# A change to a kernel

A Trainium2 kernel in raw Bass. Each change is traced through the code before it is run; then its result is given, and at the end why.

## The inputs

From the reference program:

~~~python
D_MODEL = 1024
BATCH = 1
SEQ = 256
DEPTH = 2
DEC_BATCH = 8
DEC_SEQ = 8
PAST_LEN = 1024
PAGE_SIZE = 128
N_EVEN = (DEPTH + 1) // 2
N_ODD = DEPTH // 2
H_A = 8
DK_A = 32
DV_A = 64
QK_A = H_A * 2 * DK_A
W_A = H_A * DV_A
A_COLS = 2 * QK_A + W_A
H_B = 8
N_B = 64
W_B = H_B * N_B
LORA_W = 64
LORA_A = 64
LORA_G = 128
B_COLS = 3 * W_B + LORA_W + LORA_A + LORA_G
IN_COLS_EVEN = A_COLS + B_COLS
MIX_EVEN = W_A + W_B
CHUNK = 128
G_C = 8
E_C = 2 * D_MODEL
CG = E_C // G_C
D_FF = 2816
N_EXPERTS = 8
TOP_K = 2
D_FF_E = 1408
Q_BLOCK = 128
RMS_EPS = 1e-6
LN_EPS = 1e-5
LNX_EPS = 64e-5
NEG_INF = -1e30
kernel_name = 'hybrid_diffattn_rwkv7_gmlp_moe_step'
~~~

The reference program's inputs, by name, type and shape:

~~~text
x_prompt: float32 [1, 256, 1024]
x_sample: float32 [8, 8, 1024]
cache_k: float32 [1, 80, 128, 8, 64]
cache_v: float32 [1, 80, 128, 8, 64]
state_wkv: float32 [1, 8, 8, 64, 64]
state_shift: float32 [1, 8, 1792]
page_table: int32 [8, 8]
c_prompt: float32 [1, 1024]
c_sample: float32 [8, 1024]
w_mod: float32 [2, 1024, 6144]
b_mod: float32 [2, 6144]
norm1_g: float32 [2, 1024]
norm2_g: float32 [2, 1024]
final_g: float32 [1024]
w_in_e: float32 [1, 1024, 3328]
w_out_e: float32 [1, 1024, 1024]
lam_q1: float32 [1, 32]
lam_k1: float32 [1, 32]
lam_q2: float32 [1, 32]
lam_k2: float32 [1, 32]
subln_g: float32 [1, 64]
mu_b: float32 [1, 1792]
w0: float32 [1, 512]
w_up: float32 [1, 64, 512]
a0: float32 [1, 512]
a_up: float32 [1, 64, 512]
g_up: float32 [1, 128, 512]
k_k: float32 [1, 512]
k_a: float32 [1, 512]
r_k: float32 [1, 8, 64]
lnx_g: float32 [1, 512]
lnx_b: float32 [1, 512]
w_in_o: float32 [1, 1024, 4096]
lnv_g: float32 [1, 2048]
lnv_b: float32 [1, 2048]
w_s: float32 [1, 8, 128, 128]
b_s: float32 [1, 8, 128]
w_out_o: float32 [1, 2048, 1024]
ffn_gate: float32 [1, 1024, 2816]
ffn_up: float32 [1, 1024, 2816]
ffn_down: float32 [1, 2816, 1024]
router_w: float32 [1, 1024, 8]
router_b: float32 [1, 8]
exp_gate: float32 [1, 8, 1024, 1408]
exp_up: float32 [1, 8, 1024, 1408]
exp_down: float32 [1, 8, 1408, 1024]
~~~

## The kernel

This version passes the check below. Parts that the changes do not touch are left out, as marked.

~~~python
import math
from contextlib import ExitStack
import concourse.bass as bass
import numpy as np
from concourse import mybir
F32 = mybir.dt.float32
F32R = mybir.dt.float32r
I32 = mybir.dt.int32
ALU = mybir.AluOpType
ACT = mybir.ActivationFunctionType
AX = mybir.AxisListType
ds = bass.ds
P = 128
D = 1024
KT = D // P
TP, NB, DS = 256, 8, 8
TS = NB * DS
T = TP + TS
NC_ = 1 + NB
PAST, PAGE = 1024, 128
NPG = PAST // PAGE
N_POOL = 80
H = 8
DK, DV = 32, 64
EC, GC, CHUNK = 2048, 8, 128
DFF, DFE, NE = 2816, 1408, 8
FT, FE = DFF // P, DFE // P
RING = 4
SLOT = 22 * P
CAP = 128
LAM_INIT = 0.8 - 0.6 * math.exp(0.0)
KAPPA = math.exp(-0.5)
SCALE = DK ** -0.5
# ... lines 34 to 42 stand in the diff
    IN_ORDER += [("mod", 0, _k), ("in", _k + 3)]
IN_ORDER += [("in", 7), ("in", 8)]
for _k in range(4):
    IN_ORDER += [("mod", 1, _k), ("in", _k + 9)]
N_IN_E, N_OUT_E, N_GU, N_DN = 13, 4, FT, 8
N_IN_O, N_OUT_O, N_EXP = 16, 8, 12
G_MOD0 = 0
G_IN_E = G_MOD0 + N_MOD_A
G_MOD1 = G_IN_E + N_IN_E
G_OUT_E = G_MOD1 + N_MOD_B
G_GU = G_OUT_E + N_OUT_E
G_DN = G_GU + N_GU + N_MOD_GU
G_IN_O = G_DN + N_DN
# ... lines 56 to 62 stand in the diff
    GU_ORDER += [("gu", _c), ("mod", FIRST_GU + _i, 0), ("gu", _c + 1), ("mod", FIRST_GU + _i, 1), ("gu", _c + 2),
                 ("mod", FIRST_GU + _i, 2), ("mod", FIRST_GU + _i, 3), ("gu", _c + 3)]
GU_ORDER += [("gu", _c) for _c in range(4 * UNITS_GU, N_GU)]
G_IN.update({item: G_GU + n for n, item in enumerate(GU_ORDER)})
DONE0 = RING
READ0 = 2
S_IN_E = 0
S_GU = S_IN_E + N_IN_E
S_DN = S_GU + N_GU
S_IN_O = S_DN + N_DN
S_OUT_O = S_IN_O + N_IN_O
S_EXP = S_OUT_O + N_OUT_O
N_ED = 4
N_EG = N_EXP - N_ED
FCOL = DFE // 4
class Steps:
    def __init__(self, sem, names, base=0):
        self.sem, self.names, self.base = sem, names, base
    def at(self, name, turn=0):
        return turn * len(self.names) + (self.base + self.names.index(name) + 1)
def by_four(eng, n, body):
    full = n // RING
    if full > 1:
        with eng.Fori(0, full) as i:
            for k in range(RING):
                body(i * RING + k, k, i)
    elif full:
        for k in range(RING):
            body(k, k, 0)
    for k in range(n % RING):
        body(full * RING + k, k, full)
def const_columns():
    p = np.arange(P)[:, None]
    f = np.arange(P)[None, :]
    c = {}
    c["ident"] = (p == f)
    c["block64"] = (p // 64 == f // 64)
    g = np.arange(RC)[None, :]
    r = p % RC
    c["ident32"] = (r == g)
# ... lines 103 to 149 left out
def program(nc, ctx, a, o):
# ... lines 151 to 269 left out
    silu_ready, modrow_ready, mod_turned, mod_ready = (
        sem("silu_ready"), sem("modrow_ready"), sem("mod_turned"), sem("mod_ready"))
# ... lines 272 to 278 left out
    def mod_turn(pe, unit, bank=5):
        pe.wait_ge(modrow_ready, unit + 1)
        for hh in range(2):
            mm = nc.tensor.transpose(ps[:, bank, (2 + hh) * P:(3 + hh) * P], modrow[:, hh * P:hh * P + P], ident)
        mm.then_inc(mod_turned, 1)
    def mod_row(act, unit, bank=5, read=None):
        act.wait_ge(mod_ready, unit + 1)
        nc.scalar.activation(modrow[:, :], ps[:, bank, 0:2 * P], ACT.Copy
                             ).then_inc(chunk_read if read is None else read, 4)
        act.drain().then_inc(modrow_ready, 1)
    def mod_sums(pe, g0, u, unit, bank=5):
        pe.wait_ge(silu_ready, 1)
        pe.wait_ge(mod_ready, unit + 1)
        for k in range(4):
            wait_weights(pe, g0, k, u)
            if k == 0:
                pe.wait_ge(chunk_read, RING * u + (g0 + READ0))
            mod_products(slot_view(g0, k, 2, D), k, bank)
    def mod_tensor(pe, g0, u, unit):
        mod_sums(pe, g0, u, unit)
        mod_turn(pe, unit)
    def mod_scalar(act, g0, u, unit, bank=5):
        act.wait_ge(chunk_done, RING * u + (g0 + RING + DONE0))
        mod_row(act, unit, bank)
    def mod_vector(dve, unit, bank=5):
        dve.wait_ge(mod_turned, unit + 1)
        flat = modT[:, :, :, :].rearrange("p l m c -> p (l m) c")
        fb = bmod[:, :, :].rearrange("p l m -> p (l m)")
        for hh in range(2):
            for c in range(4):
                m = 8 * unit + (hh + 2 * c)
                last = nc.vector.tensor_scalar(
                    flat[:, ds(m, 1), :], ps[:, bank:bank + 1, (2 + hh) * P + 32 * c:(2 + hh) * P + 32 * c + NC_],
                    fb[:, ds(m, 1)], None, ALU.add)
        last.then_inc(mod_ready, 1)
    h_ready, x_ready = sem("h_ready"), sem("x_ready")
    def norm_gain(dve, n, layer, sc, mod_count):
        dve.wait_ge(mod_ready, mod_count + 1)
# ... lines 317 to 339 left out
    def mod_chunk(pe, u, k, bank=6):
        if k == 0:
            pe.wait_ge(mod_ready, u + 2 + 1)
# ... lines 343 to 347 left out
    def in_e_tensor(pe):
# ... lines 349 to 364 left out
        for c in range(1, N_IN_E):
# ... lines 366 to 370 left out
            for q in range(KT):
                if q == 2 and c in MOD_TURNS:
                    mod_turn(pe, MOD_TURNS[c], 6)
                if q == 2 and c == 7:
                    pe.wait_ge(mod_ready, 2 + 1 + 1)
# ... lines 376 to 461 left out
    def residual_vector(dve, g0, n_chunks, tiles, gate_layer, gate, nm, before=None):
# ... lines 463 to 659 left out
    def in_e_vector(dve):
# ... lines 661 to 663 left out
        for c in range(1, N_IN_E):
# ... lines 665 to 669 left out
            if c in MOD_TURNS:
                mod_vector(dve, MOD_TURNS[c], 6)
# ... lines 672 to 1047 left out
        dve.drain()
        nc.vector.tensor_copy(shift_out[:, m:m + 2, :], pb[:, :, TP - 1:T:DS])
        nc.vector.tensor_tensor(diff[:, :, 1:T], pb[:, :, 0:T - 1], pb[:, :, 1:T], ALU.subtract)
        nc.vector.tensor_scalar(diff[:, :, 0:1], pb[:, :, 0:1], -1.0, None, ALU.mult)
        dve.drain()
        nc.vector.tensor_tensor(diff[:, :, TP:T:DS], shift_in[:, m:m + 2, :], pb[:, :, TP:T:DS],
                                ALU.subtract)
        dve.drain()
        for x in range(2):
            last = nc.vector.scalar_tensor_tensor(pb[:, x, :], diff[:, x, :], mu[:, m + x:m + x + 1],
                                                  pb[:, x, :], ALU.mult, ALU.add)
        if c == N_IN_E - 1:
            last.then_inc(shift_done, 1)
    shift_stored = sem("shift_rows_stored")
    rp = {n: sem("rwkv_" + n) for n in ("gates", "lora", "sig", "kk_sq", "kk_sum", "kk_root",
                                        "kk_scale", "kk_cast", "kk_read", "prep")}
    def rwkv_loads(pool):
        pool.wait_ge(sa_pe[0].sem, sa_pe[0].at("O", NB // 2 - 1))
        pool.wait_ge(kv_stored, 32)
        for dst, src in ((waup, a["wa_up"]), (gup, a["g_up"]), (scan_keep, a["scan_keep"]),
                         (S9[:, 1:9, :], a["s_init"])):
            pool.dma_start(dst, src).then_inc(rwkv_in, 16)
        pool.wait_ge(sa_pe[1].sem, sa_pe[1].at("O", NB // 2 - 1))
        nc.gpsimd.memset(QB[:, :, :], 0.0).then_inc(r_zero, 1)
    def rwkv_gates_scalar(act):
        act.wait_ge(shift_done, 1)
        nc.scalar.activation(xb[0:64, 12, :], xb[0:64, 12, :], ACT.Tanh)
        nc.scalar.activation(xb[:, 13, :], xb[:, 13, :], ACT.Sigmoid).then_inc(rp["gates"], 1)
    def rwkv_prep_scalar(act):
        act.drain()
        nc.scalar.activation(sub_sq[:, :, :], mixT[:, 0:4, :], ACT.Square).then_inc(sub["sq"], 1)
        act.wait_ge(rp["lora"], 1)
        act.wait_ge(kv_stored, 32)
        for j in range(4):
            nc.scalar.activation(cumprev[:, j, :], ps[:, j, 0:T], ACT.Sigmoid, bias=w0c[:, j:j + 1])
        for j in range(4):
            last = nc.scalar.activation(aval[:, j, :], ps[:, 4 + j, 0:T], ACT.Sigmoid,
                                        bias=a0c[:, j:j + 1])
        last.then_inc(rp["sig"], 1)
        act.wait_ge(rp["kk_sum"], 1)
# ... lines 1088 to 1101 stand in the diff
            nc.tensor.matmul(ps[:, j, 0:T], waup[0:64, j * P:j * P + P], xb[0:64, 12, :],
                             start=True, stop=True)
        for j in range(4):
            mm = nc.tensor.matmul(ps[:, 4 + j, 0:T], waup[64:P, j * P:j * P + P], xb[64:P, 12, :],
                                  start=True, stop=True)
        mm.then_inc(rp["lora"], 1)
        pe.wait_ge(rp["kk_sq"], 1)
        pe.wait_ge(rp["sig"], 1)
# ... lines 1110 to 1122 stand in the diff
        for j in range(4):
            nc.vector.tensor_scalar(kk[:, j, :], xk[:, j, :], kkc[:, j:j + 1], None, ALU.mult)
        dve.drain()
        nc.vector.tensor_tensor(tmpR[:, :, :], kk[:, :, :], kk[:, :, :], ALU.mult
                                ).then_inc(rp["kk_sq"], 1)
        nc.vector.memset(S9[:, 0, :], 0.0)
        dve.wait_ge(rp["sig"], 1)
        flat = "p j t -> p (j t)"
        for j in range(4):
            nc.vector.tensor_scalar(kmod[:, j, :], aval[:, j, :], 1.0, kac[:, j:j + 1],
                                    ALU.subtract, ALU.mult)
        dve.wait_ge(rp["kk_root"], 1)
        nc.vector.tensor_scalar(kk_rows, kk_rows, 1e-12, None, ALU.max)
        dve.drain()
        nc.vector.reciprocal(kk_rows, kk_rows).then_inc(rp["kk_scale"], 1)
        dve.wait_ge(sub["sum"], 1)
        nc.vector.tensor_scalar(sub_rows, ps[:, 4, 0:T], 1.0 / DV, RMS_EPS, ALU.mult,
                                ALU.add).then_inc(sub["var"], 1)
        nc.vector.tensor_tensor_scan(cum[:, :, :].rearrange(flat), scan_keep,
                                     cumprev[:, :, :].rearrange(flat), 0.0, ALU.mult, ALU.add)
        dve.drain()
        nc.vector.tensor_tensor(cumprev[:, :, :], cum[:, :, :], cumprev[:, :, :], ALU.subtract)
        nc.vector.scalar_tensor_tensor(kmod[:, :, :].rearrange(flat), kmod[:, :, :].rearrange(flat),
                                       1.0, xk[:, :, :].rearrange(flat), ALU.add, ALU.mult)
        dve.wait_ge(sub["root"], 1)
        nc.vector.reciprocal(sub_rows, sub_rows).then_inc(sub["scale"], 1)
        dve.wait_ge(rp["kk_cast"], 1)
        nc.vector.tensor_tensor(kk[:, :, :], kk[:, :, :], ps[:, 0:4, 0:T], ALU.mult
                                ).then_inc(rp["kk_read"], 1)
        dve.drain()
        nc.vector.scalar_tensor_tensor(nb[:, :, :].rearrange(flat), kk[:, :, :].rearrange(flat),
                                       -1.0, aval[:, :, :].rearrange(flat), ALU.mult, ALU.mult)
        dve.wait_ge(sub["cast"], 1)
        nc.vector.tensor_tensor(mixT[:, 0:4, :], mixT[:, 0:4, :], ps[:, 0:4, 0:T], ALU.mult
                                ).then_inc(sub["done"], 1)
# ... lines 1158 to 1174 stand in the diff
    def both(*names):
        return [f"{x}{h}" for x in names for h in range(2)]
    def tile_steps(part):
        pe = both("l1", "l2", "l4") + ["x"]
        pe += both("s6") if part else both("l8", "s6", "s7", "s8")
        pe += ["yr", "wc0", "wc1"] + (["as0", "wc2", "as1", "wc3"] if part else ["as0", "as1"])
        pe += ["as2", "as3"] if part else ["as2", "as3", "y"]
        dve = both("c1") + ["m"] + both("g2") + ["nq"] + both("g4")
        dve += ([] if part else both("g8")) + both("uw") + ["rw"] + [f"s{n}" for n in range(4)] + ["yt"]
        act = ["tokv", "xq", "qb", "xv", "tokb"] + (["masked"] if part else both("z", "e"))
        act += ["y0"] + [f"ac{p}" for p in range(len(PAIRS[part]))]
        return pe, dve, act
    r_pe, r_dve, r_act = sem("rtile_pe"), sem("rtile_dve"), sem("rtile_act")
    r_first, r_masked = sem("rtile_first_products"), sem("rtile_masked")
    r_zero = sem("rtile_diagonals_cleared")
    r_turn, r_prod, r_exps = sem("rtile_turned"), sem("rtile_products"), sem("rtile_exponentials")
    rpe, rdve, ract = [], [], []
    for part, _ in TILES:
        for steps, s_, names in zip((rpe, rdve, ract), (r_pe, r_dve, r_act), tile_steps(part)):
            base = steps[-1].base + len(steps[-1].names) if steps else 0
            steps.append(Steps(s_, names, base))
    HEADS = "p (h k) s -> p h k s"
    def inside(bank, n):
        return ps[:, bank, 0:4 * n * RC].rearrange("p (k x s) -> p k x s", x=n, s=RC)
    y_rw = ps[:, 4:6, :].rearrange("p b (k x t) -> p (b k) x t", x=2, t=P)
    with_rq = ps[:, 0:4, P:3 * P].rearrange("p b (k x s) -> p b k x s", x=2, s=RC)
    def heads4(m, h):
        return m[:, 4 * h:4 * h + 4]
    def tile_views(t):
        part, i = TILES[t]
        if part == 0:
            return (lambda x: x[:, :, i * P:i * P + P], lambda x: x, lambda x: x, P)
        four = "p j (b s) -> p j b s"
        return (lambda x: x[:, :, TP:T].rearrange(four, s=DS),
                lambda x: x.rearrange("p j (b s) -> p j b s", s=2 * DS)[:, :, :, 0:DS],
                lambda x: x[:, :, 0:TS].rearrange(four, s=DS), TS)
    def exps_scalar(t):
        col, stg, comp, n = tile_views(t)
        for dst, src, s_ in ((ex1, cum, -KAPPA), (ex2, cum, KAPPA), (ex3, cumprev, -KAPPA)):
            last = nc.scalar.activation(comp(dst), col(src), ACT.Exp, scale=s_)
# ... lines 1215 to 1248 left out
    def rtile_vector(dve, t):
# ... lines 1250 to 1266 left out
        if t:
            mod_vector(dve, MOD_TILE[t - 1] + 2, 6)
# ... lines 1269 to 1345 left out
    def rtile_scalar(act, t):
# ... lines 1347 to 1364 left out
            act.wait_ge(r_prod, t + 1)
            exps_scalar(t + 1)
        act.wait_ge(r_turn, 4 * t + 3)
        nc.scalar.activation(tokK, ps[:, 2, :], ACT.Copy)
        act.wait_ge(r_turn, 4 * t + 4)
        nc.scalar.activation(tokB, ps[:, 3, :], ACT.Copy).then_inc(r_act, 1)
        if part:
            act.drain()
            for dst, tok in ((tokBm, tokB), (tokKm, tokK)):
                for x in range(2):
                    last = nc.scalar.activation(dst[x], tok, ACT.Identity,
                                                scale=cst["evenodd"][:, x:x + 1])
            last.then_inc(r_act, 1)
        else:
            for s_, m, b in (("s6", Z, 0), ("s7", EZ, 4)):
                for h in range(2):
                    act.wait_ge(r_pe, P_.at(f"{s_}{h}"))
                    nc.scalar.activation(heads4(m, h).rearrange("p k t -> p (k t)"), ps[:, b + h, :],
                                         ACT.Copy).then_inc(r_act, 1)
        act.wait_ge(r_dve, D_.at("rw"))
        nc.scalar.activation(Y0, y_rw[:, :, 0, :], ACT.Copy).then_inc(r_act, 1)
        for p in range(len(PAIRS[part])):
            b = 0 if p % 2 else 2
            act.wait_ge(r_pe, P_.at(f"wc{p}"))
            if p >= 2:
                act.wait_ge(r_dve, D_.at(f"s{p - 2}"))
            nc.scalar.activation(AC[p % 2].rearrange("p (y z) n -> p y (z n)", y=2), ps[:, b:b + 2, :],
                                 ACT.Copy).then_inc(r_act, 1)
            if p == 1:
                mod_scalar(act, G_MOD1, MOD_TILE[t], MOD_TILE[t] + 2)
    def turn_tensor(bank, src):
        for j in range(4):
            last = nc.tensor.transpose(ps[:, bank, j * P:j * P + P], src[:, j, :], ident)
        last.then_inc(r_turn, 1)
    BLOCKS = [(k, slice(RC * c, RC * c + RC), c) for k in range(4) for c in range(4)]
    def first_products(pe, t, which):
        if which == "b":
            pe.wait_ge(r_prod, t + 1)
            if t:
                pe.wait_ge(r_act, ract[t - 1].at("ac3" if TILES[t - 1][0] else "ac1"))
# ... lines 1405 to 1411 stand in the diff
                hh = slice(64 * h, 64 * h + 64)
                lhsT, bank = (stB, h) if which == "b" else (stK, 2 + h)
                last = nc.tensor.matmul(
                    ps[r, bank, P + 64 * k:P + 64 * k + 64].rearrange("p (x s) -> p x s", s=RC),
                    lhsT[hh, k, cols], st[hh, 0:2, k * P + RC * c:k * P + RC * c + RC],
                    start=True, stop=True)
        last.then_inc(r_first, 1)
    def rtile_tensor(pe, t):
        part = TILES[t][0]
        col, _, _, _ = tile_views(t)
        D_, A_, P_ = rdve[t], ract[t], rpe[t]
        C = n_chunks(part)
        width = P // C
        mm_ = nc.tensor.matmul
        end = MOD_TILE[t - 1] if t else None
        def level(h, n, products):
            for k in range(4):
                at = n * RC * k
                for lhs, r0, r1, x in products:
                    for c in range(4):
                        r, g = slice(RC * c, RC * c + RC), 4 * h + k
                        w = (r1 - r0) * RC
                        last = mm_(ps[r, 4 + h, at + x * RC:at + x * RC + w], PM[r, g, lhs, :],
                                   PM[r, g, r0:r1, :].rearrange("p a s -> p (a s)"),
                                   start=True, stop=True)
            last.then_inc(r_pe, 1)
        def wide(h, bank, lhsT, rhs):
            for k, r, c in BLOCKS:
                g = 4 * h + k
                last = mm_(ps[r, bank + h, k * P:k * P + P], lhsT[r, g, :], rhs[r, g, :],
                           start=True, stop=True)
            last.then_inc(r_pe, 1)
        pe.wait_ge(r_masked, t + 1)
        for h in range(2):
            level(h, 1, ((1, 0, 1, 0),))
        if end is not None:
            mod_turn(pe, end + 2, 6)
        for h in range(2):
            pe.wait_ge(r_dve, D_.at(f"c1{h}"))
            level(h, 3, ((1, 0, 1, 0), (0, 1, 3, 1)))
# ... lines 1452 to 1454 left out
        if end is not None:
            pe.wait_ge(mod_ready, end + 2 + 2)
# ... lines 1457 to 1534 left out
            for j in range(4):
                for q in (0, 64):
                    h = slice(q, q + 64)
                    c = slice(j * P + width * cc, j * P + width * cc + width)
                    last = mm_(ps[h, 7, c], S_[h, 64 * j:64 * j + 64],
                               RW[h, j, width * cc:width * cc + width], start=True, stop=True)
            return last
        pe.wait_ge(r_act, A_.at("masked" if part else "tokb"))
        pair_products(0)
        pair_products(1)
        pe.wait_ge(r_dve, D_.at("rw"))
        pe.wait_ge(r_act, A_.at("y0"))
        mod_sums(pe, G_MOD1, MOD_TILE[t], MOD_TILE[t] + 2)
        for p in range(4 if part else 0):
            for cc in PAIRS[1][p]:
                last = state_outputs(cc, S9[:, cc + 1, :])
            pe.wait_ge(r_act, A_.at(f"ac{p}"))
            if p:
                pe.wait_ge(r_dve, D_.at(f"s{p - 1}"))
            for y, cc in enumerate(PAIRS[1][p]):
                change = state_change(p, y, S9[:, cc + 1, :], 256 * y)
            change.then_inc(r_pe, 1)
            if p + 2 < 4:
                pair_products(p + 2)
        for cc in range(0 if part else 4):
            pe.wait_ge(r_act, A_.at(f"ac{cc // 2}"))
            if cc:
                pe.wait_ge(r_dve, D_.at(f"s{cc - 1}"))
            S_ = Sodd[:, 0, :] if cc % 2 else S9[:, 0, :]
            state_change(cc // 2, cc % 2, S_, 0).then_inc(r_pe, 1)
            last = state_outputs(cc, S_)
            if cc == 3:
                last.then_inc(r_pe, 1)
            if cc in (1, 2):
                first_products(pe, t + 1, "bk"[cc - 1])
    po = {n: sem("rwkv_post_" + n) for n in ("rk", "rk_sum", "bonus", "g", "g_read", "mean", "cent",
                                             "sq", "sum", "var", "root", "scale", "cast")}
    def rwkv_post_scalar(act):
        act.wait_ge(po["cent"], 1)
        nc.scalar.activation(post_sq[:, :, :], yT, ACT.Square).then_inc(po["sq"], 1)
        act.wait_ge(po["g"], 1)
# ... lines 1576 to 1582 stand in the diff
            mm = nc.tensor.matmul(ps[:, j, 0:T], block64, yT[:, j, :], start=True, stop=True)
        mm.then_inc(po["mean"], 1)
        pe.wait_ge(po["rk"], 1)
        for j in range(4):
            mm = nc.tensor.matmul(ps[:, 4 + j, 0:T], block64, post_rk[:, j, :], start=True,
                                  stop=True)
        mm.then_inc(po["rk_sum"], 1)
        pe.wait_ge(po["cent"], 1)
        for j in range(4):
            mm = nc.tensor.matmul(ps[:, j, 0:T], gup[:, j * P:j * P + P], xb[:, 13, :], start=True,
                                  stop=True)
        mm.then_inc(po["g"], 1)
# ... lines 1595 to 1607 stand in the diff
        dve.drain()
        for j in range(4):
            last = nc.vector.tensor_scalar(post_rk[:, j, :], post_rk[:, j, :], rkc[:, j:j + 1],
                                           None, ALU.mult)
        last.then_inc(po["rk"], 1)
        dve.wait_ge(po["mean"], 1)
        nc.vector.scalar_tensor_tensor(yT, ps[:, 0:4, 0:T], -1.0 / 64, yT, ALU.mult, ALU.add
                                       ).then_inc(po["cent"], 1)
        dve.wait_ge(po["rk_sum"], 1)
        nc.vector.tensor_tensor(bonus[:, :, :], ps[:, 4:8, 0:T], xv, ALU.mult
                                ).then_inc(po["bonus"], 1)
# ... lines 1619 to 1625 stand in the diff
        dve.wait_ge(po["cast"], 1)
        nc.vector.tensor_tensor(yT, yT, ps[:, 4:8, 0:T], ALU.mult)
        dve.drain()
        for j in range(4):
            nc.vector.tensor_scalar(yT[:, j, :], yT[:, j, :], lgc[:, j:j + 1], lbc[:, j:j + 1],
                                    ALU.mult, ALU.add)
        dve.drain()
# ... lines 1633 to 1639 stand in the diff
            rtile_scalar(act, t)
        rwkv_post_scalar(act)
    def rwkv_vector(dve):
        rwkv_prep_vector(dve)
        for t in range(3):
            rtile_vector(dve, t)
        rwkv_post_vector(dve)
    def rwkv_tensor(pe):
        rwkv_prep_tensor(pe)
        for which in "bk":
            first_products(pe, 0, which)
        for t in range(3):
            rtile_tensor(pe, t)
        rwkv_post_tensor(pe)
    sgate = [arena[:, at_sgate + x * T:at_sgate + x * T + T] for x in range(2)]
    htmp = arena[:, at_htmp:at_htmp + 2 * T].rearrange("p (a t) -> p a t", t=T)
    hid_act, hid_ready = sem("gate_silu"), sem("hidden_ready")
    gu_read, gu_mod_read = sem("gu_read"), sem("gu_mod_read")
    def gu_bank(c):
        return 2 * (c % 2)
    def gu_weights(c):
        return ring[:, G_IN["gu", c] % RING, 0:KT * 2 * P].rearrange("p (k n) -> p k n", n=P)
    def gu_hi(act, c):
        in_landed(act, ("gu", c))
        if c < 2:
            act.wait_ge(chunk_done, c + (G_GU - 1 + DONE0))
        else:
            in_done(act, ("gu", c - 2))
        act_copy(parts(S_GU, c, 2 * KT, P)[0], gu_weights(c)).then_inc(hi_ready, 1)
    def gu_lo(dve, c):
        dve.wait_ge(hi_ready, c + (S_GU + 1))
        hi, lo = parts(S_GU, c, 2 * KT, P)
        nc.vector.tensor_tensor(lo, gu_weights(c), hi.bitcast(F32), ALU.subtract).then_inc(lo_ready, 1)
    def gu_tensor(pe):
        tile_wait = norm_tile_wait(norms[1])
        for c in range(N_GU):
            pe.wait_ge(lo_ready, c + (S_GU + 1))
            if c < 2:
                wait_psum(pe, G_GU, c)
            else:
# ... lines 1680 to 1689 left out
            if c < 4 * UNITS_GU:
                if c % 4 == 3:
                    mod_turn(pe, FIRST_GU + 2 + c // 4)
                else:
                    mod_chunk(pe, FIRST_GU + c // 4, c % 4, 5)
                if c % 4 == 2:
                    mod_chunk(pe, FIRST_GU + c // 4, 3, 5)
# ... lines 1697 to 1700 left out
    def gu_scalar(act):
        for c in range(N_GU):
# ... lines 1703 to 1706 left out
            if c < 4 * UNITS_GU and c % 4 == 3:
                in_done(act, ("mod", FIRST_GU + c // 4, 3))
                mod_row(act, FIRST_GU + 2 + c // 4, 5, gu_mod_read)
# ... lines 1710 to 1712 left out
    def gu_vector(dve):
        dve.drain().then_inc(hid_ready, 2)
        dve.wait_ge(lo_ready, S_GU + 1)
        for c in range(N_GU):
            if c % 4 == 0 and 0 < c <= 4 * UNITS_GU:
                mod_vector(dve, FIRST_GU + 2 + c // 4 - 1)
# ... lines 1719 to 1732 left out
        dve.drain().then_inc(chunk_read, N_GU + N_MOD_GU)
# ... lines 1734 to 2178 left out
        before = len([q for q in range(j) if expert_slot(q) == s])
# ... lines 2180 to 2439 left out
        for b in range(3):
            rows = P if b < 2 else TS
            last = nc.vector.tensor_scalar(token_is[:, b * P:b * P + rows], cst["iota"][:, 0:rows],
                                           slot_ids[:, 4 + b:5 + b], ones[:, 0:1], ALU.is_equal, ALU.mult)
        last.then_inc(slots_known, 1)
        nm = norms[4]
        for m in range(KT):
            dve.wait_ge(last_pe, m + 1)
            sums = ps[:, last_bank(m), 0:T]
            bs = "p (b s) -> p b s"
            x = xT[:, m, :]
            nc.vector.tensor_tensor(gtmp[:, :].rearrange(bs, s=DS), sums[:, TP:T].rearrange(bs, s=DS),
                                    modT[:, 1, G2 + m, 1:NC_].unsqueeze(2).to_broadcast([P, NB, DS]), ALU.mult)
            nc.vector.scalar_tensor_tensor(x[:, 0:TP], sums[:, 0:TP], modT[:, 1, G2 + m, 0:1], x[:, 0:TP],
                                           ALU.mult, ALU.add)
            dve.drain()
            nc.vector.tensor_tensor(x[:, TP:T], x[:, TP:T], gtmp[:, :], ALU.add).then_inc(x_tile, 1)
            if m >= 2:
                dve.wait_ge(sq_tile, KT * nm.i + m)
                nc.vector.tensor_tensor(nm.total, nm.total, nm.sq[:, m - 1, :], ALU.add).then_inc(total_tile, 1)
            dve.drain()
    EARLY = RING + 2
    def load_first(sp, start, end):
        for c in range(start, end):
            sp.wait_ge(chunk_done, c + (G_MOD0 + 1))
            sp.dma_start(ring[:, slot(G_MOD0, c), 0:2 * D], a["w_mod"][c]
                         ).then_inc(landed[slot(G_MOD0, c)], 16)
    def load_weights(sp):
        def phase(g0, n, w, c0=0):
            size = w.shape[2]
            def body(c, k, i):
                sp.wait_ge(chunk_done, c + (g0 + 1))
                sp.dma_start(ring[:, slot(g0, k), 0:size],
                             w[ds(c + c0, 1)].rearrange("o p n -> p (o n)")
                             ).then_inc(landed[slot(g0, k)], 16)
            by_four(sp, n, body)
        for item in IN_ORDER:
            g = G_IN[item]
            src = a["w_in_e"][item[1]] if item[0] == "in" else a["w_mod"][N_MOD_A + 4 * item[1] + item[2]]
            sp.wait_ge(chunk_done, g + 1)
# ... lines 2480 to 2486 stand in the diff
        phase(G_MOD1 + N_MOD_ATTN + 8, N_MOD_B - N_MOD_ATTN - 8, a["w_mod"], N_MOD_A + N_MOD_ATTN + 8)
        phase(G_OUT_E, N_OUT_E, a["w_out_e"])
        for item in GU_ORDER:
            g = G_IN[item]
            src = a["ffn_gu"][item[1]] if item[0] == "gu" else a["w_mod"][N_MOD_A + 4 * item[1] + item[2]]
            sp.wait_ge(chunk_done, g + 1)
            sp.dma_start(ring[:, g % RING, 0:KT * 2 * P], src).then_inc(landed[g % RING], 16)
        phase(G_DN, N_DN, a["ffn_down"])
        phase(G_IN_O, N_IN_O, a["w_in_o"])
        phase(G_OUT_O, N_OUT_O, a["w_out_o"])
        def load(j, chunk):
            sp.dma_start(ring[:, expert_slot(j), :],
                         a["exp_w"][ds(chunk, 1)].rearrange("o p n -> p (o n)")
                         ).then_inc(landed[expert_slot(j)], 16)
        for j in range(EARLY):
            if j < RING:
                sp.wait_ge(chunk_done, G_EXP + DONE0 + j - RING + 1)
            else:
                sp.wait_ge(lo_exp, j - RING + 1)
            load(j, j)
        def body(e, t):
            for j in range(EARLY, N_EXP + EARLY):
                sp.wait_ge(lo_exp, N_EXP * t + (j - RING + 1))
                load(j, e * N_EXP + j)
        each_expert(sp, body)
        n = sp.value_load(rounds_i[0:1, 0:1], min_val=1, max_val=3)
        for j in range(EARLY):
            sp.wait_ge(landed[expert_slot(j)], 16 * expert_use(j, n * NE))
    CONST_LOADS = [
        (gains[:, :, :], a["gains"]), (bmod[:, :, :], a["b_mod"]), (colsE[:, :], a["colsE"]),
        (lamw[:, :, :].rearrange("p a k -> p (a k)"), a["lamv"].partition_broadcast(P)),
        (ptab[:, :], a["page_table"])]
    N_CONST_LOADS = len(CONST_LOADS) + 1
    block = ctx.enter_context(nc.Block())
    @block.sync
    def _(sp):
        sp.dma_start(cT[:, :, :], a["c_t"]).then_inc(cond_in, 16)
        load_first(sp, 0, 2)
        sp.dma_start(xT[:, :, :], a["x_t"]).then_inc(inputs_in, 16)
        sp.dma_start(consts[:, :], a["consts"]).then_inc(inputs_in, 16)
        load_first(sp, 2, N_MOD_A)
# ... lines 2528 to 2534 left out
        for dst, src in CONST_LOADS:
            pool.dma_start(dst, src).then_inc(consts_in, 16)
        pool.dma_start(shift_in[:, :, :], a["shift"]).then_inc(consts_in, 16)
        pool.wait_ge(hi_ready, S_IN_E + 1)
        pool.dma_start(attc, a["attc"]).then_inc(attn_consts_in, 16)
        pool.wait_ge(proj_copied, 6)
        pool.dma_start(o["k"], projT[:, 4:8, :]).then_inc(kv_stored, 16)
        pool.dma_start(o["v"], projT[:, 8:12, :]).then_inc(kv_stored, 16)
        values_load(pool)
        pool.dma_start(o["shift"], shift_out[:, :, :]).then_inc(shift_stored, 16)
        rwkv_loads(pool)
        pool.wait_ge(rw_over, 1)
        pool.dma_start(o["wkv"], S9[:, :, :]).then_inc(kv_stored, 16)
        pool.wait_ge(kv_stored, 16 * 3)
        pool.wait_ge(mix_ready, 1)
        split_lo_all(pool, G_GU, S_GU, 1, 2 * KT, P)
        pool.wait_ge(lo_ready, S_DN + 1)
        for c in range(1, N_DN):
            split_lo(pool, G_DN, S_DN, c, c, 0, FT, P)
        odd_loads(pool)
        v_norm_sample(pool)
        pool.wait_ge(v_ready_sample, 2)
        pool.dma_start(o["cv"], vtk[0:TS, 2, :]).then_inc(kv_stored, 16)
        router_loads(pool)
        pool.wait_ge(lo_ready, S_OUT_O + 2)
        split_lo_all(pool, G_OUT_O + 2, S_OUT_O + 2, N_OUT_O - 2, *out_o_kn)
        pool.wait_ge(kv_stored, 16 * 4)
        pool.wait_ge(shift_stored, 16)
        experts_zero(pool)
        expert_pool(pool)
    @block.scalar
    def _(act):
        act.wait_ge(cond_in, 16)
        nc.scalar.activation(cT[:, :, :], cT[:, :, :], ACT.Silu).then_inc(silu_ready, 1)
        act.wait_ge(inputs_in, 32)
        first_square_scalar(act)
        mod_scalar(act, G_MOD0, 0, 0)
        root_scalar(act, norms[0])
        mod_scalar(act, G_MOD0, 1, 1)
        in_hi(act, 0)
        high_scalar(act, norms[0], lambda: in_hi(act, 1))
# ... lines 2576 to 2582 stand in the diff
        with act.Fori(1, NB // 2 - 1) as i:
            sattn_scalar(act, i, False, True)
        rwkv_gates_scalar(act)
        sattn_scalar(act, NB // 2 - 1, False, False)
        sattn_mix(act, 1, NB // 2 - 1)
        rwkv_scalar(act)
        for m in range(KT):
            if m == 4:
                gu_split_first(act)
            square_scalar(act, norms[1], m)
        root_scalar(act, norms[1])
        high_scalar(act, norms[1])
        gu_scalar(act)
        for c in range(1, N_DN):
            split_hi(act, act_copy, G_DN, S_DN, c, c, 0, FT, P)
            if c >= 2:
                square_scalar(act, norms[2], c - 2)
        for m in range(KT - 2, KT):
            square_scalar(act, norms[2], m)
        root_scalar(act, norms[2])
        split_hi_all(act, G_IN_O, S_IN_O, 1, *odd_kn)
        high_scalar(act, norms[2])
        split_hi_all(act, G_IN_O + 1, S_IN_O + 1, 1, *odd_kn)
        in_o_scalar(act)
        for c in range(2, N_OUT_O):
            split_hi(act, act_copy, G_OUT_O, S_OUT_O, c, c, 0, *out_o_kn)
            square_scalar(act, norms[3], c - 2)
        act.wait_ge(kv_stored, 16 * 4)
        expert_hi(act, 0, 0)
        for m in range(KT - 2, KT):
            square_scalar(act, norms[3], m)
        root_scalar(act, norms[3])
        nc.scalar.activation(small[:, 46:47], eps, ACT.Exp)
        high_scalar(act, norms[3])
        router_scalar(act)
        expert_hi(act, 1, 0)
        expert_scalar(act)
        for m in range(KT):
            square_scalar(act, norms[4], m)
        root_scalar(act, norms[4])
    @block.vector
    def _(dve):
        nc.vector.memset(small[:, 44:45], RMS_EPS)
        nc.vector.memset(ones[:, :], 1.0).then_inc(ones_ready, 1)
        dve.drain().then_inc(mod_ready, 1)
        dve.drain().then_inc(chunk_read, READ0)
        dve.wait_ge(inputs_in, 32)
        dve.drain().then_inc(x_ready, 1)
        first_square_totals(dve)
        dve.wait_ge(consts_in, 16 * N_CONST_LOADS)
        mod_vector(dve, 0)
        first_rstd_vector(dve)
        mod_vector(dve, 1)
        norm_gain(dve, 0, 0, SC1, 2)
        dve.drain()
        norm_vector(dve, norms[0])
        in_e_vector(dve)
        dve.wait_ge(proj_ready, 1)
# ... lines 2641 to 2647 stand in the diff
            sattn_vector(dve, i, True)
        sattn_vector(dve, NB // 2 - 1, False)
        rwkv_vector(dve)
        dve.wait_ge(kv_stored, 16 * 3)
        residual_vector(dve, G_OUT_E, N_OUT_E, 2, 0, G1, norms[1])
        norm_vector(dve, norms[1])
        gu_vector(dve)
        residual_vector(dve, G_DN, N_DN, 1, 0, G2, norms[2])
        norm_vector(dve, norms[2])
        v_norm_vector(dve)
        mixed_vector(dve)
        residual_vector(dve, G_OUT_O, N_OUT_O, 1, 1, G1, norms[3], first_experts_low(dve))
        norm_vector(dve, norms[3])
        router_vector(dve)
        expert_vector(dve)
        last_norm_vector(dve)
    @block.tensor
    def _(pe):
        pe.drain().then_inc(chunk_done, DONE0)
        for par in range(2):
            pe.drain().then_inc(sa_pe[par].sem, 4)
        pe.wait_ge(ones_ready, 1)
        mod_sums(pe, G_MOD0, 0, 0)
        pe.wait_ge(inputs_in, 32)
        first_square_sums(pe)
        mod_turn(pe, 0)
# ... lines 2674 to 2682 stand in the diff
        sattn_tensor(pe, NB // 2 - 1, False, False)
        sattn_outputs(pe, 1, NB // 2 - 1)
        rwkv_tensor(pe)
        out_e_tensor(pe)
        gu_tensor(pe)
        down_split(pe, G_DN, S_DN, N_DN, FT, (hid_hi, hid_lo), norms[2],
                   tile_wait=lambda e, q: e.wait_ge(hid_ready, q + 3))
        in_o_tensor(pe)
        down_split(pe, G_OUT_O, S_OUT_O, N_OUT_O, EC // P, (um_hi, um_lo), norms[3], KT * 256,
                   tile_wait=lambda e, q: e.wait_ge(gated_lo, q + 1))
        router_tensor(pe)
        expert_tensor(pe)
        square_sums(pe, norms[4])
        spread_tensor(pe, norms[4])
def kernel(**inputs):
    import concourse.bacc as _bacc
    from concourse.bass_utils import run_bass_kernel_spmd as _run
    n = {k: np.asarray(v) for k, v in inputs.items()}
    def tiles(w, cols):
        k, m = w.shape
        return w.reshape(k // P, P, m // cols, cols).transpose(2, 1, 0, 3).reshape(m // cols, P, -1)
    def columns(v):
        return v.reshape(-1, P).T
    x = np.concatenate([n["x_prompt"].reshape(TP, D), n["x_sample"].reshape(TS, D)])
    c = np.concatenate([n["c_prompt"], n["c_sample"], np.zeros((32 - NC_, D), np.float32)])
    k, v = n["cache_k"][0], n["cache_v"][0]
    wo = n["w_in_o"][0]
    ws = n["w_s"][0].transpose(2, 0, 1)
    gu = np.stack([tiles(n["ffn_gate"][0], P), tiles(n["ffn_up"][0], P)], 2)
    ew = np.stack([np.concatenate(
        [np.stack([tiles(n["exp_gate"][0][e], FCOL), tiles(n["exp_up"][0][e], FCOL)], 1).reshape(N_EG, P, -1),
         tiles(n["exp_down"][0][e], 256)]) for e in range(NE)])
    given = {
        "x_t": x.reshape(T, KT, P).transpose(2, 1, 0),
        "c_t": c.reshape(32, KT, P).transpose(2, 1, 0),
        "consts": np.concatenate(list(const_columns().values()), 1),
        "attc": attention_constants(),
        "scan_keep": scan_mask(),
        "gains": np.stack([columns(g) for g in (n["norm1_g"][0], n["norm2_g"][0], n["norm1_g"][1],
                                                n["norm2_g"][1], n["final_g"])], 1),
# ... lines 2723 to 2735 left out
        "w_mod": n["w_mod"].reshape(2, 4, 2, P, 6, D).transpose(0, 4, 1, 3, 2, 5).reshape(48, P, -1),
# ... lines 2737 to 2773 left out
~~~

## The check

Each version is built for the chip and then run in the instruction-level simulator with its race detector on. The run must end, and the outputs must be finite and agree with the reference within bounds. A version can fail by a data race, a semaphore race, a deadlock, NaN or inf, wrong values, a read of memory that it has not written, or a refusal by the build. The simulator fills memory that was never written with NaN and refuses most reads of bytes that still belong to an earlier tile. The race detector takes semaphore waits and drains, with what follows from them, as order. Queue order serves between TensorE's matmuls and transposes, except in the row-tile case below; on another engine it does not order a compute instruction's write after an earlier compute instruction's read, whatever the distance. It also counts as data races, when nothing orders them, two engines on one PSUM bank and 32-partition quadrant, reads included; two matmuls from different row tiles of one tiling mode into one bank and quadrant; and two Pool instructions in which different Q7 cores both read or both write the same 16 partitions, the cores being counted from each operand's start partition. A wait on an engine's compute instruction covers its earlier compute instructions. Most reads of SBUF or PSUM bytes last written under another tensor's name are refused, padding included.

## Change 1, to the kernel above

~~~diff
--- before.py
+++ after.py
@@ -34,9 +34,9 @@
 RMS_EPS, LN_EPS, LNX_EPS = 1e-6, 1e-5, 64e-5
 RC = 32
 SH1, SC1, G1, SH2, SC2, G2 = (KT * i for i in range(6))
-N_MOD_A, N_MOD_B, N_MOD_GU = 2 * 4, 9 * 4, 1 * 4
+N_MOD_A, N_MOD_B, N_MOD_GU = 2 * 4, 8 * 4, 2 * 4
 N_MOD_IN = 2
-N_MOD_ATTN = 3 * 4
+N_MOD_ATTN = 2 * 4
 IN_FIRST = (0, 4, 8, 2, 6, 10) + tuple(range(12, 26, 2))
 IN_ORDER = [("in", c) for c in range(3)]
 for _k in range(4):
@@ -56,7 +56,7 @@
 G_OUT_O = G_IN_O + N_IN_O
 G_EXP = G_OUT_O + N_OUT_O
 G_IN = {item: G_IN_E + n for n, item in enumerate(IN_ORDER)}
-FIRST_GU, UNITS_GU = 9, 1
+FIRST_GU, UNITS_GU = 8, 2
 GU_ORDER = []
 for _i in range(UNITS_GU):
     _c = 4 * _i
@@ -1088,14 +1088,13 @@
         nc.scalar.activation(kk_rows, ps[:, 0, 0:T], ACT.Sqrt).then_inc(rp["kk_root"], 1)
         act.wait_ge(sub["var"], 1)
         nc.scalar.activation(sub_rows, sub_rows, ACT.Sqrt).then_inc(sub["root"], 1)
-        mod_scalar(act, G_MOD1, 3, 5)
+        mod_scalar(act, G_MOD1, 2, 4)
         act.wait_ge(rp["prep"], 1)
         exps_scalar(0)
-        mod_scalar(act, G_MOD1, 4, 6)
+        mod_scalar(act, G_MOD1, 3, 5)
     def rwkv_prep_tensor(pe):
         pe.wait_ge(rp["gates"], 1)
         pe.wait_ge(rwkv_in, 64)
-        pe.wait_ge(mod_ready, 4 + 1 + 1)
         for par in range(2):
             pe.wait_ge(sa_act[par].sem, sa_act[par].at("ms", NB // 2 - 1))
         for j in range(4):
@@ -1110,13 +1109,13 @@
         head_sums(tmpR, 0).then_inc(rp["kk_sum"], 1)
         pe.wait_ge(sub["sq"], 1)
         head_sums(sub_sq, 4).then_inc(sub["sum"], 1)
-        mod_tensor(pe, G_MOD1, 3, 5)
+        mod_tensor(pe, G_MOD1, 2, 4)
         pe.wait_ge(rp["kk_scale"], 1)
         head_cast(kk_rows, 0).then_inc(rp["kk_cast"], 1)
         pe.wait_ge(sub["scale"], 1)
         pe.wait_ge(rp["kk_read"], 1)
         head_cast(sub_rows, 0).then_inc(sub["cast"], 1)
-        mod_tensor(pe, G_MOD1, 4, 6)
+        mod_tensor(pe, G_MOD1, 3, 5)
     def rwkv_prep_vector(dve):
         dve.wait_ge(rwkv_in, 64)
         dve.wait_ge(sa_pe[1].sem, sa_pe[1].at("F", NB // 2 - 1))
@@ -1158,17 +1157,17 @@
         dve.drain().then_inc(rp["prep"], 1)
         nc.vector.tensor_scalar(mixT[:, 0:4, :], mixT[:, 0:4, :], sgc, 1.0 - LAM_INIT, ALU.mult,
                                 ALU.mult)
-        mod_vector(dve, 5)
+        mod_vector(dve, 4)
         scaled_vector(dve, 0)
         scaled_r_vector(dve, 0)
-        mod_vector(dve, 6)
+        mod_vector(dve, 5)
         nc.vector.memset(stV[:, :, :], 0.0)
         dve.drain()
         _, stg, _, _ = tile_views(2)
         nc.vector.tensor_copy(stg(stV), xv[:, :, TP:T].rearrange("p j (b s) -> p j b s", s=DS))
         inverse_start_vector(dve, 0)
     TILES = ((0, 0), (0, 1), (1, 0))
-    MOD_TILE = (5, 6, 7)
+    MOD_TILE = (4, 5, 6)
     def n_chunks(part):
         return 2 * 4 if part else 4
     PAIRS = (((0, 1), (2, 3)), ((0, 2), (1, 3), (4, 6), (5, 7)))
@@ -1405,7 +1404,7 @@
                 pe.wait_ge(modrow_ready, MOD_TILE[t - 1] + 2 + 1)
             else:
                 pe.wait_ge(sub["done"], 1)
-                pe.wait_ge(mod_ready, 4 + 2 + 2)
+                pe.wait_ge(mod_ready, 3 + 2 + 2)
         for k, r, c in BLOCKS:
             cols = slice(RC * c, RC * c + RC)
             for h in range(2):
@@ -1576,7 +1575,7 @@
         nc.scalar.activation(gg[:, :, :], ps[:, 0:4, 0:T], ACT.Copy).then_inc(po["g_read"], 1)
         act.wait_ge(po["var"], 1)
         nc.scalar.activation(post_rows, post_rows, ACT.Sqrt).then_inc(po["root"], 1)
-        mod_scalar(act, G_MOD1, 8, 8 + 2, 6)
+        mod_scalar(act, G_MOD1, 7, 7 + 2, 6)
     def rwkv_post_tensor(pe):
         pe.wait_ge(r_dve, rdve[2].at("yt"))
         for j in range(4):
@@ -1595,13 +1594,13 @@
         pe.wait_ge(po["sq"], 1)
         pe.wait_ge(po["bonus"], 1)
         head_sums(post_sq, 4).then_inc(po["sum"], 1)
-        mod_turn(pe, 7 + 2)
-        mod_sums(pe, G_MOD1, 8, 8 + 2, 6)
+        mod_turn(pe, 6 + 2)
+        mod_sums(pe, G_MOD1, 7, 7 + 2, 6)
         pe.wait_ge(po["scale"], 1)
         pe.wait_ge(modrow_ready, 8 + 2 + 1)
         head_cast(post_rows, 4).then_inc(po["cast"], 1)
         pe.wait_ge(mix_ready, 1)
-        mod_turn(pe, 8 + 2, 6)
+        mod_turn(pe, 7 + 2, 6)
     def rwkv_post_vector(dve):
         dve.drain().then_inc(rw_over, 1)
         nc.vector.tensor_tensor(post_rk[:, :, :], xr, kmod[:, :, :], ALU.mult)
@@ -1619,7 +1618,7 @@
         dve.wait_ge(po["sum"], 1)
         nc.vector.tensor_scalar(post_rows, ps[:, 4, 0:T], 1.0 / 64, LNX_EPS, ALU.mult,
                                 ALU.add).then_inc(po["var"], 1)
-        mod_vector(dve, 7 + 2)
+        mod_vector(dve, 6 + 2)
         dve.wait_ge(po["root"], 1)
         nc.vector.reciprocal(post_rows, post_rows).then_inc(po["scale"], 1)
         dve.wait_ge(po["g_read"], 1)
@@ -1633,7 +1632,7 @@
         nc.vector.tensor_tensor(yT, yT, bonus[:, :, :], ALU.add)
         dve.drain()
         nc.vector.tensor_tensor(yT, yT, gg[:, :, :], ALU.mult).then_inc(mix_ready, 1)
-        mod_vector(dve, 8 + 2, 6)
+        mod_vector(dve, 7 + 2, 6)
     def rwkv_scalar(act):
         rwkv_prep_scalar(act)
         for t in range(3):
@@ -2480,7 +2479,6 @@
             sp.dma_start(ring[:, g % RING, 0:KT * 2 * P], src).then_inc(landed[g % RING], 16)
             if item == ("in", 8):
                 first_keys(sp)
-        phase(G_MOD1 + N_MOD_ATTN - 4, 4, a["w_mod"], N_MOD_A + N_MOD_ATTN - 4)
         other_keys(sp)
         phase(G_MOD1 + N_MOD_ATTN, 2 * 4, a["w_mod"], N_MOD_A + N_MOD_ATTN)
         sp.wait_ge(r_pe, rpe[0].at("l81"))
@@ -2576,7 +2574,6 @@
         for par in range(2):
             act.drain().then_inc(sa_act[par].sem, 4)
         in_e_scalar(act)
-        mod_scalar(act, G_MOD1, 2, 4)
         sattn_newvalues(act, 0, 0)
         sattn_exp(act, 0, 0)
         sattn_scalar(act, 0, True, True)
@@ -2641,7 +2638,6 @@
         sattn_queries(dve, 0, 0)
         shift_vector(dve, N_IN_E - 1)
         sattn_queries(dve, 1, 0)
-        mod_vector(dve, 4)
         sattn_max(dve, 0, 0)
         sattn_weights(dve, 0, 0)
         with dve.Fori(0, NB // 2 - 1) as i:
@@ -2674,9 +2670,8 @@
         spread_tensor(pe, norms[0])
         mod_tensor(pe, G_MOD0, 1, 1)
         in_e_tensor(pe)
-        mod_tensor(pe, G_MOD1, 2, 4)
+        pe.wait_ge(mod_ready, 4 + 1)
         sattn_scores(pe, 0, 0)
-        pe.wait_ge(mod_ready, 4 + 1 + 1)
         sattn_tensor(pe, 0, True, True)
         with pe.Fori(1, NB // 2 - 1) as i:
             sattn_tensor(pe, i, False, True)
~~~

### Trace

1. Hunks in order.
 - Constants: `N_MOD_B` 36 to 32, `N_MOD_GU` 4 to 8, `N_MOD_ATTN` 12 to 8. `FIRST_GU, UNITS_GU` go from 9, 1 to 8, 2.
 - `rwkv_prep_scalar` and `rwkv_prep_tensor`: units u=3,4 (rows 5,6) become u=2,3 (rows 4,5). A `mod_ready` wait is removed from the tensor part.
 - `rwkv_prep_vector`: `mod_vector` 5,6 become 4,5. `MOD_TILE` becomes (4,5,6).
 - `first_products`: the `mod_ready` wait goes from 8 to 7.
 - Post part: u=8 becomes u=7, and rows 9,10 become 8,9, on scalar, tensor and vector.
 - `load_weights`: the four-chunk phase before `other_keys` is removed.
 - Scalar, vector and tensor blocks: the unit u=2 before sample attention is removed; PE gets `pe.wait_ge(mod_ready, 4 + 1)`.

2. Chunk numbering. Do the loads still cover all 48 modulation chunks? Part A takes 8 and `IN_ORDER` takes u=0,1 (8 chunks). The phase at `G_MOD1 + N_MOD_ATTN` loads 8 chunks, u=2,3. The next starts at `G_MOD1 + N_MOD_ATTN + 8`, offset 16, with 32-16=16 chunks, u=4..7. GU loads u=8,9. The total is 8+8+8+16+8=48, which matches the 48 rows of `w_mod`. `G_OUT_E` uses `N_MOD_B`, and `G_DN` uses `N_GU + N_MOD_GU`, so the positions stay contiguous. `GU_ORDER` has 2 groups of four gu chunks, then the rest from 8 to 21. Closed by these sums.

3. `mod_ready` values. It starts at 1 from `dve.drain().then_inc(mod_ready, 1)`, and `mod_vector` of row r raises it to r+2. Rows 0,1 give 3, and the two in-phase rows 2,3 give 5. The new wait `4 + 1` is 5, so it asks for row 3 and can be met. The later removed wait of 6 in `rwkv_prep_tensor` concerned row 4, which now does not exist at that point. `mod_sums(..., unit=4)` waits for `mod_ready` 5. Nothing hangs here.

4. Bank order at the removed place. Row 3 is turned in bank 6 (`mod_turn(pe, MOD_TURNS[c], 6)`), and DVE reads it in `mod_vector(dve, MOD_TURNS[c], 6)`. PE waits for 5 before `sattn_scores`, so that read is over before attention matmuls. The added wait closes it.

5. The prep part. PE `mod_tensor(pe, G_MOD1, 2, 4)` writes bank 5 sums. Did ACT finish reading bank 5 from the lora products? ACT reads `ps[:, 4 + j, 0:T]` and increments `rp["sig"]`, and PE executes `pe.wait_ge(rp["sig"], 1)` earlier in its stream. Then `mod_turn` waits for `modrow_ready` 5. ACT reaches `mod_scalar(act, G_MOD1, 2, 4)` after `sub["root"]`, which needs DVE's `sub["var"]`, and that needs only `sub["sum"]`, issued by PE before. The row is written and 5 is reached. DVE reads the turned row 4 at `mod_vector(dve, 4)` and `mod_ready` becomes 6; PE's second `mod_tensor`, row 5, waits for 6. DVE raises it to 7 at `mod_vector(dve, 5)`. `first_products` waits `3 + 2 + 2` = 7. Consistent.

6. Tiles. For t=0, `mod_sums` u=4, row 6, waits for `mod_ready` 7; ACT's `mod_scalar` at p==1 brings `modrow_ready` to 7. For t=1, `first_products` "b" needs `MOD_TILE[0] + 2 + 1` = 7, `mod_turn` row 6 needs 7, DVE raises `mod_ready` to 8, and PE waits `end + 2 + 2` = 8. For t=2, row 7: `modrow_ready` 8, `mod_ready` 9. The last tile's `mod_sums` is u=6, row 8, and ACT raises `modrow_ready` to 9. All meet.

7. The post part, PE stream: `mod_turn(pe, 6 + 2)` waits for `modrow_ready` 9, which is met. `mod_sums(pe, G_MOD1, 7, 7 + 2, 6)` waits for `mod_ready` 10. DVE's `mod_vector(dve, 6 + 2)` stands before its wait for `po["root"]` and raises `mod_ready` to 10, so this is met. Then come `pe.wait_ge(po["scale"], 1)` and the unaltered line `pe.wait_ge(modrow_ready, 8 + 2 + 1)`, a threshold of 11.

8. Who can raise `modrow_ready` to 11? `mod_row` adds one by `act.drain().then_inc(modrow_ready, 1)`. Rows 0..3 give 4, prep gives 6, the tiles give 9, and `mod_scalar(act, G_MOD1, 7, 7 + 2, 6)` gives 10. Before the change the post row was 10, so 11 was exactly its own value. Now the eleventh increment belongs to row 10, in `gu_scalar`: `mod_row(act, FIRST_GU + 2 + c // 4, 5, gu_mod_read)` with c=3. That instruction stands behind `in_done(act, ("mod", FIRST_GU + c // 4, 3))` and, inside `mod_row`, `act.wait_ge(mod_ready, 11)`.

9. Can ACT get there while PE is held? The products of ("mod", 8, k) are issued in `gu_tensor` by `mod_chunk`, which PE runs after `rwkv_post_tensor` and `out_e_tensor`. Also `mod_ready` 11 needs DVE's `mod_vector(dve, 7 + 2, 6)`, which follows `dve.wait_ge(po["cast"], 1)`. `po["cast"]` is incremented by `head_cast(post_rows, 4)`, the very instruction behind PE's wait. So PE waits for ACT's row 10, which needs PE and DVE, and DVE waits for PE. The cycle has no other way out. Could an omitted line add an increment? If some hidden line added one, the thresholds `unit + 1` of `mod_turn` would be one too low for the rows they protect; the row counts of steps 5 to 7 agree with one increment per row.

10. GU, briefly: `mod_turn` at c=3,7 uses rows 10,11, and `mod_vector` at c=4,8 uses `FIRST_GU + 2 + c // 4 - 1`, again 10 and 11. This agrees, but is never reached. The interior of `gu_tensor` is partly left out.

11. Weighing. Renumbering is consistent for loads, `mod_ready`, the tiles and GU. One threshold kept its old number: `modrow_ready` 11 where only 10 can be reached. No earlier fault showed in the prep or tile parts, and the stop is certain on every schedule. The forecast is that PE stops at the post cast, DVE at `po["cast"]`, ACT afterwards in waits that depend on DVE, and the run ends as a deadlock.

Verdict before the run: it deadlocks (chance of passing: 3 in 100).

### Result

The version deadlocked.

~~~text
DeadlockException: Deadlock detected!
simulate(): machine quiescent with 26 timeline(s) still parked — deadlock:
  Core 0: DVE waits for PE, PE waits for ACT, ACT waits for DVE.
  The program has branches, so an instruction said to be still to come may never run.
  Core 0: DVE is stuck at I-3587 (TensorTensor, kernel.py:1626): rwkv_post_cast (Sem208) is 0 and must be >= 1. PE I-8218 (
~~~

## Trying a fix

Steps 7 to 9 found this. DVE I-3587 sees `rwkv_post_cast` (Sem208) at 0 and needs 1; PE's `modrow_ready` threshold 11 exceeds the reachable 10. The message is cut at PE I-8218. The wait must name row 9, giving 10; no second printed slip appears.

~~~diff
--- before.py
+++ after.py
@@ -1598,5 +1598,5 @@
         mod_sums(pe, G_MOD1, 7, 7 + 2, 6)
         pe.wait_ge(po["scale"], 1)
-        pe.wait_ge(modrow_ready, 8 + 2 + 1)
+        pe.wait_ge(modrow_ready, 7 + 2 + 1)
         head_cast(post_rows, 4).then_inc(po["cast"], 1)
         pe.wait_ge(mix_ready, 1)
~~~

ACT raises `modrow_ready` to 10 after reading row 9 from bank 6, so PE may then issue `head_cast(post_rows, 4)` over banks 4 to 7, and the order over bank 6 is kept. DVE can go on and raise `mod_ready` to 11. What remains is the two-unit GU part, never reached so far and partly left out, where a count or a bank reuse could still fail. Its printed numbers agree, so a pass is likely. Chance of passing: 88 in 100.

The patched version passed the check.

The patched version passes, so the `modrow_ready` threshold was the only fault the check met, and the two-unit GU part runs to its end; it was not run on a chip. The patch cures the fault: PE still waits for ACT's read of row 9 before the cast. It gives up no part of the change. The guess that the cast covers banks 4 to 7 rests on the left-out body of `head_cast`, but DVE's read of `ps[:, 4:8, 0:T]` bears it out.

## Why change 1 failed

The rule that decides the case comes from the code: a threshold must be reachable by increments that can come without that wait being passed. Before the change the post row was row 10, so `8 + 2 + 1` was its own value, and the wait was both reachable and tight.

A chip would hang too; the hang page of the Trainium skill lists unsatisfiable semaphore waits as a cause.

The trace in hindsight. The forecast of the trace was right, and steps 7 to 9 decided it.

One side claim is false. Step 5 says `sub["var"]` "needs only `sub["sum"]`"; in DVE's stream it also stands behind `rp["sig"]` and `rp["kk_root"]`, both given earlier by ACT, so the conclusion holds.

Step 4 leans on `MOD_TURNS`, whose values are not printed. Step 9's answer about a hidden extra increment was an inference; the reported ring and the passing patched version agree with one increment per row. The renumberings of steps 2, 3, 6 and 10 stand in the patched version.

To carry over. When units of work are renumbered, recount every absolute wait on their counting semaphores, including waits in unaltered context lines, against the increments that can come without that wait being passed. A threshold one too high takes its increment from later work that may depend on the waiter.
